# A change to a kernel

A Trainium2 kernel in raw Bass. Each change is traced through the code before it is run; then its result is given, and at the end why.

## The inputs

From the reference program:

~~~python
D_MODEL = 1024
BATCH = 1
SEQ = 128
DEPTH = 2
DEC_BATCH = 1
DEC_SEQ = 512
PAST_LEN = 128
GRID_W = 64
N_EVEN = (DEPTH + 1) // 2
N_ODD = DEPTH // 2
NORM_EPS = 1e-6
GDN_HEADS = 4
GDN_DK = 128
GDN_DV = 128
GDN_CONV_W = 5
GDN_CHUNK = 64
HY_CH = 512
HY_ORDER = 2
HY_CONV_W = 3
HY_EMB = 33
HY_BANDS = (HY_EMB - 1) // 2
HY_FILTER_HIDDEN = 64
HY_DECAY_TARGET = 1e-2
HY_SHORT_DECAY_PCT = 0.3
HY_LONG_DECAY_PCT = 1.5
GQA_HEADS = 4
GQA_KV_HEADS = 2
GQA_HEAD_DIM = 128
MLA_HEADS = 4
MLA_Q_RANK = 256
MLA_KV_RANK = 128
MLA_NOPE_DIM = 128
MLA_ROPE_DIM = 64
MLA_V_DIM = 128
ROPE_THETA = 10000.0
Q_BLOCK = 128
GDN_QK_W = GDN_HEADS * GDN_DK
GDN_W = GDN_HEADS * GDN_DV
EVEN_SPLITS = (GDN_QK_W, GDN_QK_W, GDN_W, 2 * GDN_HEADS, 2 * GDN_HEADS, GDN_W, HY_CH, HY_CH, HY_CH, HY_CH)
EVEN_IN = sum(EVEN_SPLITS)
EVEN_MIX = GDN_W + HY_CH
GQA_W = GQA_HEADS * GQA_HEAD_DIM
GQA_KV_W = GQA_KV_HEADS * GQA_HEAD_DIM
MLA_W = MLA_HEADS * MLA_V_DIM
ODD_IN = sum(ODD_SPLITS)
~~~

The reference program's inputs, by name, type and shape:

~~~text
x_prompt: float32 [1, 128, 1024]
x_sample: float32 [1, 512, 1024]
state_gdn_fwd: float32 [1, 1, 4, 128, 128]
state_gdn_bwd: float32 [1, 1, 4, 128, 128]
cache_gqa_k: float32 [1, 1, 128, 2, 128]
cache_gqa_v: float32 [1, 1, 128, 2, 128]
cache_mla_ckv: float32 [1, 1, 128, 128]
cache_mla_kpe: float32 [1, 1, 128, 64]
c: float32 [1, 1024]
c_ctx: float32 [1024]
mod_w: float32 [2, 1024, 3072]
mod_b: float32 [2, 3072]
pre_norm_g: float32 [2, 1024]
post_norm_g: float32 [2, 1024]
even_in_w: float32 [1, 1024, 4112]
gdn_conv_w: float32 [1, 5, 1536]
gdn_a_log: float32 [1, 2, 4]
gdn_dt_bias: float32 [1, 2, 4]
gdn_norm_g: float32 [1, 128]
hyena_conv_w: float32 [1, 3, 1536]
hyena_conv_b: float32 [1, 1536]
hyena_ffn_w1: float32 [1, 33, 64]
hyena_ffn_b1: float32 [1, 64]
hyena_ffn_w2: float32 [1, 64, 64]
hyena_ffn_b2: float32 [1, 64]
hyena_ffn_w3: float32 [1, 64, 2048]
hyena_sin_freq: float32 [1, 2, 64]
hyena_bias: float32 [1, 2, 512]
even_out_w: float32 [1, 1024, 1024]
odd_in_w: float32 [1, 1024, 2496]
gqa_q_norm_g: float32 [1, 128]
gqa_k_norm_g: float32 [1, 128]
mla_q_norm_g: float32 [1, 256]
mla_q_up: float32 [1, 256, 768]
mla_kv_norm_g: float32 [1, 128]
mla_kv_up: float32 [1, 128, 1024]
odd_out_w: float32 [1, 1024, 1024]
~~~

## The kernel

This version passes the check below. Parts that the changes do not touch are left out, as marked.

~~~python
import math
from contextlib import ExitStack
import numpy as np
import concourse.bass as bass
from concourse import mybir
F32 = mybir.dt.float32
I32 = mybir.dt.int32
ALU = mybir.AluOpType
ACT = mybir.ActivationFunctionType
AXX = mybir.AxisListType.X
P = 128
D = 1024
KD = D // P
LS, LP = 512, 128
NT = (LS + LP) // P
TS = LS // P
TP = TS
TOK = LS + LP
# ... lines 19 to 24 left out
RQ, RKV, ROPE = 256, 128, 64
WC = 256
# ... lines 27 to 31 left out
LEVELS = [16, 32, 64]
# ... lines 33 to 44 left out
FILLS = [("film", 2), ("vectors", 2), ("film2", 2), ("filt0", 2 * NT), row((0, 0)), ("filt1", 2 * NT),
         col((0, 0)), row((0, 1)), row((0, 2))] \
    + SPEC_PAIRS[0:2] + [col((0, 1)), col((0, 2)), row((0, 3))] + SPEC_PAIRS[2:4] + [col((0, 3)), row((0, 4))] \
    + SPEC_PAIRS[4:6] + [col((0, 4)), row((0, 5))] + SPEC_PAIRS[6:7] + [col((0, 5)), row((0, 6))] \
    + SPEC_PAIRS[7:9] + [col((0, 6)), row((0, 7))] + SPEC_PAIRS[9:10] + [col((0, 7))] \
    + [("hT0", 2 * NT)] + with_two("hv0", 0) + with_two("hv1", 2) + with_two("hx10", 4) + [("tr_hv", NT)] \
    + with_two("hx11", 6) + with_two("hx20", 8) \
    + [("tr_hx", NT), ("fft0", 10), ("hx21", 3), ("hg0", 3), ("fft0_back", 5), ("ab", 1), ("fft1", 10), ("hg1", 3),
       ("in_q0", 3), ("fft1_back", 5)] + with_two("in_q1", 10) + [
         ("in_k0", 3), ("cumsum", 1), ("tr_q", NT), ("in_k1", 3), ("in_v0", 3), ("tr_k", NT),
         ("sums01", 4), ("in_v1", 3), ("back", 2 * NT), ("keys01", 4), ("sums23", 4), ("in_z1", 3), ("sums4", 2),
         ("tr_v", NT),
         ("inv0", CHAINS[0]), ("inv0_0", 3 * CHAINS[0]), ("keys2", 2), ("inv0_1", 3 * CHAINS[0]), ("keys3", 2),
         ("inv0_2", 3 * CHAINS[0]), ("keys4", 2), ("in_z0", 3),
         ("inv1", CHAINS[1]), ("inv1_0", 3 * CHAINS[1]), ("inv1_1", 3 * CHAINS[1]), ("inv1_2", 3 * CHAINS[1]),
         ("scan", 10 * NT),
# ... lines 61 to 68 stand in the diff
    start, at = {}, 0
    for name, n in fills:
        start[name] = at
# ... lines 72 to 80 stand in the diff
        n = {"s": 5, "t": 5, "p": 1}[kind] if UNITS[u][0] == "sample" else 1
        table[u] = dict(table[u] or {}, **{kind: at})
        at += n
        if kind == "p" and u in GATE_UNITS:
            table[u]["g"] = at
            at += 2
    return table
def inverse_fills(start):
    sums = {0: start["sums01"], 1: start["sums01"] + 2, 2: start["sums23"], 3: start["sums23"] + 2,
            4: start["sums4"]}
    keys = {0: start["keys01"], 1: start["keys01"] + 2, 2: start["keys2"], 3: start["keys3"], 4: start["keys4"]}
    groups = []
    for n, tiles in enumerate(GROUPS):
        groups.append({"tiles": tiles, "chains": [(t, d) for t in tiles for d in range(2)], "T1": start[f"inv{n}"],
                       "levels": [start[f"inv{n}_{l}"] for l in range(len(LEVELS))]})
    return groups, sums, keys
SCAN = [TP, 0, 1, 2, 3]
NORM_ORDER = [TP, 1, 2, 0, 3]
def constants():
# ... lines 100 to 120 left out
    for name, n in (("", LS), ("_p", LP)):
        order = times if n == LS else np.arange(n)
# ... lines 123 to 130 left out
        out["k_pos" + name] = np.ascontiguousarray(
            np.concatenate([tt, np.cos(f * wpos), -np.sin(f * wpos)], axis=-1).astype(f32)[order].T)
        deltas = np.abs(np.linspace(math.log(1e-2) / 1.5, math.log(1e-2) / 0.3, CH, dtype=f32))
        out["k_window" + name] = np.exp(-tt * deltas[None, :]).astype(f32)[order]
    pos = np.arange(LS)
    parts = []
    for width in (128, ROPE):
# ... lines 138 to 148 left out
def program(nc, a, out, consts):
    start = fill_starts(FILLS)
    ctx = ExitStack()
    with ctx:
        def sb(name, shape, dt=F32):
            return ctx.enter_context(nc.sbuf_tensor(name, shape, dt))
        def sem(name):
            return ctx.enter_context(nc.semaphore(name))
# ... lines 157 to 176 left out
        ssum = sb("ssum", [P, 2, 2, 4])
        nmax = sb("nmax", [P, 2, 4])
        rsum = sb("rsum", [P, 2, 4])
# ... lines 180 to 184 left out
        phase = sb("phase", [P, 28704])
        def view(at, *shape):
            n = int(np.prod(shape))
            v = phase[:, at:at + n]
# ... lines 189 to 240 left out
        base = [[pflat[:, at:at + BASE * n].rearrange("p (h c) -> p h c", h=n) for at in (192, 192 + BASE * n)]
                for n in TH]
        bases = [pflat[:, 192:192 + 2 * BASE * n].rearrange("p (h c) -> p h c", h=2 * n) for n in TH]
        part = [[pflat[:, at:at + BASE * n].rearrange("p (h c) -> p h c", h=n) for at in (576, 768)] for n in TH]
# ... lines 245 to 249 left out
        rr, vn, S, Sp = dec[0], dec[1], gm0[0], gm0[1]
# ... lines 251 to 256 left out
        rope, g_rows = view(7936, TS, 384), view(9472, 3, P)
        q_up, kv_up = view(9856, 2, 768), view(11392, 1024)
        c_k, c_ckv, c_kpe = view(12416, 2 * P), view(12672, P), view(12800, ROPE)
        oq, ok = view(13056, H, TOK), view(15616, 2, TOK + P)
        mqT, ckvT = view(17152, 2, TOK), view(18432, TOK + P)
        qnT, qpT = view(19200, H, TOK), view(21760, H, TOK)
        qpe, knT = view(24320, NT, WC), view(25600, H, TOK + P)
        vm, kpT = hflat[:, 0:3072].rearrange("p (t n) -> p t n", t=NT + 1), hflat[:, 3072:3072 + TOK + P]
        prob = [view(0, H, 640), view(2560, H, 640)]
# ... lines 266 to 323 left out
        kd_ready = sem("kd_ready")
        S_ready = sem("S_ready")
        osq_ready = sem("osq_ready")
        oss_ready = sem("oss_ready")
        orstd_ready = sem("orstd_ready")
        on_ready = sem("on_ready")
        diag_ready = sem("diag_ready")
        ysq_ready = sem("ysq_ready")
        yrstd_ready = sem("yrstd_ready")
        x_ready = sem("x_ready")
        z_ready = sem("z_ready")
        osum_ready = sem("osum_ready")
# ... lines 336 to 342 stand in the diff
        hy_rows = [start[name] for name in ("hv0", "hv1", "hx10", "hx11", "hx20", "hx21")]
        hy_gates = [start["hg0"], start["hg1"]]
        tr_hy = [start["tr_hv"], start["tr_hx"]]
        qkv_f = [start[f"in_{c}{j}"] for c in "qkv" for j in range(2)]
        spec_f = [[start["spec%d" % (5 * o + j // 2)] + j % 2 for j in range(10)] for o in range(2)]
        row_f = {which: start[row(which)[0]] for which in EARLY + LATE + LAST}
        col_f = {which: start[col(which)[0]] for which in EARLY + LATE + LAST}
# ... lines 350 to 356 stand in the diff
        def wait_full(eng, f):
            eng.wait_ge(bank_full[f % BANKS], f // BANKS + 1)
        def wait_free(eng, f):
            if f >= BANKS:
                eng.wait_ge(bank_free[f % BANKS], f // BANKS)
        def wait_drained(eng, f):
            eng.wait_ge(bank_free[f % BANKS], f // BANKS + 1)
        def full(f):
            return bank_full[f % BANKS]
        def free(f):
            return bank_free[f % BANKS]
        def wchunk(i):
# ... lines 369 to 371 left out
        def toks(t):
            return slice(t * P, t * P + P)
        def cols(t):
            return slice(t * P, t * P + P) if t < TS else slice(CMP, CMP + P)
        def halves(ap, b):
            return ap.rearrange("p (h n two b) -> p h n two b", h=H, two=2, b=b)
        def chunk_list():
# ... lines 379 to 401 left out
            for n, c0 in enumerate((GQ0, GQ0 + WC, GK0, GK0 + WC, MQ0, MQ0 + WC)):
                lst.append((odd, c0, WC if n < 5 else RKV + ROPE, start["in_tm"] + NT * n + NT - 1))
            for j, c0 in enumerate((GG0, GG0 + WC, MG0, MG0 + WC)):
                lst.append((odd, c0, WC, start["in_g"] + 3 * j + 2))
            for j in range(4):
                lst.append((a["odd_out_w"][0], WC * j, WC, start["out1"] + NT * j + NT - 1))
# ... lines 408 to 425 left out
        def _(sp):
            for half in range(2):
                at = slice(64 * half, 64 * half + 64)
                sp.dma_start(film_w[at, 258:260], a["hyena_sin_freq"][0].rearrange("l c -> c l")).then_inc(film_col, 16)
                sp.dma_start(film_w[at, 256:257], a["hyena_ffn_b1"][0].rearrange("(c o) -> c o", o=1))\
# ... lines 431 to 447 left out
            sp.dma_start(window[:, 0:TS, :], consts["k_window"].rearrange("(t p) n -> p t n", p=P)).then_inc(window_in, 16)
            sp.dma_start(window[:, TP, :], consts["k_window_p"]).then_inc(window_in, 16)
# ... lines 450 to 456 left out
            sp.dma_start(x[:, 0:TS, :], a["x_sample"][0].rearrange("(t p) d -> p t d", p=P)).then_inc(x_in, 16)
            sp.dma_start(x[:, TP, :], a["x_prompt"][0]).then_inc(x_in, 16)
            for i in range(3, len(chunks)):
                load_chunk(i)
            for t in range(NT):
                sp.wait_ge(x_ready, NT + t + 1)
                dst = out["y_sample"][0, toks(t), :] if t < TS else out["y_prompt"][0]
# ... lines 464 to 466 left out
        def _(pool):
# ... lines 468 to 537 left out
            def root_heads(n):
                pool.wait_ge(oss_ready, n + 1)
                st = slice(4 * NORM_ORDER[n], 4 * NORM_ORDER[n] + 4)
                inverse_roots(stat[:, 1, st], stat[:, 0, st], P, orstd_ready)
            for i, s in enumerate(SCAN):
                for d in range(2):
                    t = s if d == 0 or s == TP else TS - 1 - s
# ... lines 545 to 567 left out
            pool.dma_start(x[:, 0:TS, :], a["x_sample"][0].rearrange("(t p) d -> p t d", p=P)).then_inc(xback_in, 16)
            pool.dma_start(x[:, TP, :], a["x_prompt"][0]).then_inc(xback_in, 16)
# ... lines 570 to 580 left out
            pool.dma_start(rope, consts["k_rope"].rearrange("(t p) n -> p t n", p=P)).then_inc(odd_in, 16)
# ... lines 582 to 584 left out
            pool.dma_start(kv_up, a["mla_kv_up"][0]).then_inc(odd_in, 16)
            pool.dma_start(c_k, a["cache_gqa_k"][0, 0].rearrange("t h d -> t (h d)")).then_inc(odd_in, 16)
            pool.dma_start(c_ckv, a["cache_mla_ckv"][0, 0]).then_inc(odd_in, 16)
            pool.dma_start(c_kpe, a["cache_mla_kpe"][0, 0]).then_inc(odd_in, 16)
            wait_full(pool, start["in_g"] + 11)
            nc.gpsimd.memset(kpT[ROPE:P, :], 0.0).then_inc(wide_zero, 1)
            pool.wait_ge(wide_zero, 1)
            nc.gpsimd.memset(qpT[ROPE:P, :, :], 0.0).then_inc(wide_zero, 1)
            pool.wait_ge(wide_zero, 2)
            pool.wait_ge(onorm_ready, NT)
            wait_drained(pool, start["in_tm"] + 6 * NT - 1)
            pool.dma_start(out["new_gqa_k"][0, 0].rearrange("t h d -> t (h d)"), ztm[:, TP, 2, :]).then_inc(stored, 16)
            pool.dma_start(out["new_gqa_v"][0, 0].rearrange("t h d -> t (h d)"), v_all[:, TP, :]).then_inc(stored, 16)
# ... lines 598 to 604 stand in the diff
                if n == KD:
                    wait_full(pool, units[GATE_UNITS[0]]["g"] + 1)
                nc.gpsimd.tensor_tensor(diag1[:, n % KD, :], ident[:, :],
                                        gcol_l[1][:, n % KD, n // KD:n // KD + 1].broadcast_to([P, P]),
                                        ALU.mult).then_inc(diag_ready, 1)
            for t in range(NT):
                pool.wait_ge(ysq_ready, NT + t + 1)
                inverse_roots(yst[:, 1, t:t + 1], yst[:, 0, t:t + 1], D, yrstd_ready)
        @block.scalar
        def _(act):
            steps = [0]
            def chained(ins):
# ... lines 617 to 619 left out
            def square_x(layer, t):
# ... lines 621 to 626 left out
                nc.scalar.activation(sqs_l[layer], x[:, t, :], ACT.Square, accum_out=stat[:, 0, t:t + 1])\
# ... lines 628 to 664 left out
            def scale_x(t):
                act.wait_ge(rstd_ready, t + 1)
                nc.scalar.activation(x[:, t, :], x[:, t, :], ACT.Copy, scale=stat[:, 1, t:t + 1])\
                    .then_inc(xn_ready, 1)
            act.wait_ge(taps_ready, 4)
            for o in range(2):
# ... lines 671 to 685 left out
                for s, dst in enumerate((specP, specQ)):
                    take_even(spec_f[o][8 + s], dst[o][:, TP, :])
# ... lines 688 to 692 left out
            def modulate_x(layer, tiles):
                for t in tiles:
# ... lines 695 to 698 left out
                    for k in range(4):
                        c = 0 if t < TS else 1
                        ins = nc.scalar.activation(hT[:, k, toks(t)], bank(f)[:, k * P:k * P + P],
                                                   ACT.Identity, bias=modc_l[layer][:, k, c:c + 1],
                                                   scale=acol_l[layer][:, k, c:c + 1])
# ... lines 704 to 746 left out
            chained(nc.scalar.activation(gsm[:, T1, :, :], gsm[:, T1, :, :], ACT.Exp))
            nc.scalar.activation(gsm[:, T1, :, :], gsm[:, T1, :, :], ACT.Ln, bias=1.0)
            nc.scalar.activation(alog, alog, ACT.Exp)
            nc.scalar.activation(gsm[:, BE, :, :], ab[:, :, 8:16], ACT.Exp, scale=-1.0).then_inc(g_act, 1)
# ... lines 751 to 754 left out
            def take_decays(t):
                for d in range(2):
# ... lines 757 to 760 left out
                    for h in range(H):
                        ins = nc.scalar.activation(dec[t % 2][:, d, h * P:h * P + P], bank(f)[:, h * P:h * P + P],
                                                   ACT.Relu, bias=gsm[:, CS, t, 4 * d + h:4 * d + h + 1], scale=-1.0)
                    ins.then_inc(free(f), 1)
                    wait_drained(act, f)
                    nc.scalar.activation(dec[t % 2][:, d, :], dec[t % 2][:, d, :], ACT.Exp, scale=-1.0)\
# ... lines 767 to 771 left out
            nc.scalar.activation(gsm[:, EG, :, :], gsm[:, CS, :, :], ACT.Exp)
            nc.scalar.activation(gsm[:, GL, :, :], gsm[:, TOT, :, :], ACT.Exp)
            nc.scalar.activation(gsm[:, KDF, :, :], gsm[:, KDF, :, :], ACT.Exp).then_inc(g_act, 1)
# ... lines 775 to 783 left out
            chained(nc.scalar.activation(stat[:, 1, :], stat[:, 0, :], ACT.Ln, scale=float(P), bias=eps[:, 1:2]))
            chained(nc.scalar.activation(gsm[:, T3, :, 0:4], gsm[:, T3, :, 0:4], ACT.Ln, bias=eps[:, 0:1]))
            nc.scalar.activation(stat[:, 1, :], stat[:, 1, :], ACT.Exp, scale=-0.5)
            nc.scalar.activation(gsm[:, T3, :, 0:4], gsm[:, T3, :, 0:4], ACT.Exp, scale=-0.5).then_inc(rinv_ready, 1)
            take_rows(qkv_f[5], 11)
            for t in range(NT):
                for n, dst in enumerate((qT, kT)):
                    f = start["back"] + 2 * t + n
                    wait_full(act, f)
                    nc.scalar.activation(dst[:, :, toks(t)], bank(f).rearrange("p (h c) -> p h c", h=H), ACT.Copy)\
# ... lines 794 to 817 left out
            def square_heads(n):
                t = NORM_ORDER[n]
                step = {TP: 0, 1: 3, 2: 3, 0: 4, 3: 4}[t]
# ... lines 821 to 835 left out
            def take_output(layer):
                for j in range(4):
                    for t in range(NT):
# ... lines 839 to 842 left out
                        if j == 3:
# ... lines 844 to 848 left out
                            nc.scalar.activation(sqs, y[:, t, :], ACT.Square, accum_out=yst[:, 0, t:t + 1])\
# ... lines 850 to 863 left out
            for j in range(6):
                for t in range(NT):
                    f = start["in_tm"] + NT * j + t
                    n = WC if j < 5 else RKV + ROPE
# ... lines 868 to 871 left out
            for t in range(NT):
                z = ztm[:, t, :, :].rearrange("p j c -> p (j c)")
                for n in range(8):
# ... lines 875 to 877 left out
                    nc.scalar.activation(pflat[:, lo:lo + w], z[:, lo:lo + w], ACT.Square,
                                         accum_out=ostat[:, 0, t, n:n + 1]).then_inc(z_ready, 1)
            act.wait_ge(osum_ready, 1)
            chained(nc.scalar.activation(ostat[:, 1, :, :], ostat[:, 0, :, :], ACT.Ln))
            nc.scalar.activation(ostat[:, 1, :, :], ostat[:, 1, :, :], ACT.Exp, scale=-0.5).then_inc(oinv_ready, 1)
            for j in range(4):
                take_gates(start["in_g"] + 3 * j, 2 * j)
            for t in range(NT + 1):
                f = start["tr_att"] + 3 * t
                if t < NT:
                    f += 1
                    wait_full(act, f)
                    nc.scalar.activation(ok[:, :, toks(t)], bank(f)[:, 0:2 * P].rearrange("p (h c) -> p h c", h=2),
                                         ACT.Copy)
                    for k in range(2):
                        ins = nc.scalar.activation(mqT[:, k, toks(t)], bank(f)[:, (2 + k) * P:(3 + k) * P], ACT.Copy,
                                                   scale=vec1[:, 97 + k:98 + k])
                    ins.then_inc(free(f), 1)
                    f += 1
                    wait_full(act, f)
                    nc.scalar.activation(ckvT[:, toks(t)], bank(f)[:, 0:P], ACT.Copy)
                    nc.scalar.activation(kpT[0:ROPE, toks(t)], bank(f)[0:ROPE, P:2 * P], ACT.Copy).then_inc(free(f), 1)
                else:
                    wait_full(act, f)
                    nc.scalar.activation(ok[:, :, toks(t)], bank(f)[:, 0:2 * P].rearrange("p (h c) -> p h c", h=2),
                                         ACT.Copy)
# ... lines 904 to 911 stand in the diff
                f = start["q_nope"] + H
                wait_full(act, f)
                nc.scalar.activation(dst[:, :, LS:TOK], bank(f).rearrange("p (h c) -> p h c", h=H), ACT.Copy)\
                    .then_inc(free(f), 1)
            for t in range(NT):
                f = start["q_pe"] + t
# ... lines 918 to 923 stand in the diff
            for g in range(2):
                f = start["k_nope"] + H + g
                wait_full(act, f)
                nc.scalar.activation(knT[:, 2 * g:2 * g + 2, LS:TOK + P],
                                     bank(f).rearrange("p (h c) -> p h c", h=2), ACT.Copy).then_inc(free(f), 1)
            for t in range(NT + 1):
                f = start["v_up"] + t
                wait_full(act, f)
                nc.scalar.activation(vm[:, t, :], bank(f), ACT.Copy).then_inc(free(f), 1)
            for t in range(NT):
                f = start["tr_qpe"] + t
# ... lines 935 to 967 stand in the diff
                    exponentials(u + 2)
                if u in GATE_UNITS:
                    take_gate_rows(units[u]["g"], 2 * GATE_UNITS.index(u), 1)
            take_output(1)
        @block.tensor
        def _(pe):
            def mm(o, l, r, first=True, last=True):
                return nc.tensor.matmul(o, l, r, start=first, stop=last)
            idn = ident[:, :]
            def keep_busy(f, n):
                wait_free(pe, f)
                for _ in range(n):
                    mm(bank(f), idn, masks[:, :])
# ... lines 981 to 1027 left out
            for o in range(2):
                for t in range(NT):
                    for s in range(2):
                        f = start[f"filt{o}"] + 2 * t + s
                        wait_free(pe, f)
                        mm(bank(f), h2[:, toks(t)], w3[:, o, s, :]).then_inc(full(f), 1)
# ... lines 1034 to 1038 left out
            def spectrum(o, j):
# ... lines 1040 to 1043 left out
                parts = [[(cos[0], p[:, 0, :])], [(cos[2], p[:, 2, :])],
# ... lines 1045 to 1049 left out
                         [(dft_p[:, 0:P], p[:, TP, :])], [(dft_p[:, P:2 * P], m[:, TP, :])]][j]
                for n, (table, taps) in enumerate(parts):
                    ins = mm(bank(f), table, taps, n == 0, n == len(parts) - 1)
# ... lines 1053 to 1065 left out
            def turn_x(layer, src):
                for t in range(NT):
                    if layer == 1:
                        for which in {0: LAST[0:2], 1: LAST[2:3], 2: LAST[3:4]}.get(t, ()):
                            gather_modulation(which)
                        keep_busy(turned_f[1][2 * t], (2, 1, 1, 2, 2)[t])
# ... lines 1072 to 1111 left out
            def parity_cols(t):
                return slice(t, LS, 4) if t < TS else cols(t)
# ... lines 1114 to 1124 left out
            for o in range(2):
# ... lines 1126 to 1134 left out
                for s in range(2):
                    wait_free(pe, f)
                    mm(bank(f), dft_p[:, s * P:s * P + P], hy_v[:, TP, :]).then_inc(full(f), 1)
# ... lines 1138 to 1147 left out
                Yp = [YP[:, TP, :], YQ[:, TP, :]]
                pe.wait_ge(YQ_ready, 2 * o + 2)
                if o == 0:
                    for r in (0, 2, 1, 3):
                        pe.wait_ge(Ysum_ready, 1 + r % 2)
                        wait_free(pe, f)
                        for k, part in enumerate((Yc, Ys)):
                            ins = mm(bank(f), idft[:, k, toks(r)], part[r], k == 0, k == 1)
# ... lines 1156 to 1165 left out
                    for t in range(NT):
                        for k in range(KD):
                            ins = mm(bank(f)[:, 16 * t:16 * t + 16], hT[:, k, toks(t)], abw[:, k, :], k == 0, k == KD - 1)
                    ins.then_inc(full(f), 1)
                else:
                    pe.wait_ge(Ysum_ready, 4)
                    for m in range(4):
                        wait_free(pe, f)
                        for r in (0, 2, 1, 3):
                            for k, part in enumerate((Yc, Ys)):
                                ins = mm(bank(f)[:, r:LS:4], part[r][:, m * P:m * P + P], idft[:, k, toks(r)],
# ... lines 1177 to 1197 left out
            def key_products(t):
                for m, other in enumerate((kT, qT)):
                    f = key_f[t] + m
                    wait_free(pe, f)
                    for h in range(H):
                        ins = mm(bank(f)[:, h * P:h * P + P], kT[:, h, toks(t)], other[:, h, toks(t)])
# ... lines 1204 to 1222 left out
            keep_busy(sum_f[0], 5)
# ... lines 1224 to 1226 left out
            keep_busy(start["back"], 4)
# ... lines 1228 to 1238 left out
            keep_busy(start["tr_v"], 2)
            turn_cm(start["tr_v"], v_cm, 12)
            wait_drained(pe, start["back"] + 2 * NT - 1)
            for g in inv_groups:
                chains, nch = g["chains"], len(g["chains"])
                keep_busy(g["T1"], 5 if g is inv_groups[1] else 3)
# ... lines 1245 to 1274 left out
            for i, s in enumerate(SCAN):
                fs = start["scan"] + 10 * i
                St = Sp if s == TP else S
                tt = [s, s if s == TP else TS - 1 - s]
                for d in range(2):
# ... lines 1280 to 1286 left out
                    for h in range(H):
                        ins = mm(bank(fs + d)[:, h * P:h * P + P], kT[:, h, toks(tt[d])], St[:, d, h * P:h * P + P])
                    ins.then_inc(full(fs + d), 1)
                for d in range(2):
                    wait_free(pe, fs + 2 + d)
                    for h in range(H):
                        ins = mm(bank(fs + 2 + d)[:, h * P:h * P + P], qT[:, h, toks(tt[d])],
# ... lines 1294 to 1317 left out
            for n, t in enumerate(NORM_ORDER):
                keep_busy(start["tr_o"] + n, 1)
                pe.wait_ge(on_ready, n + 1)
                turn4(start["tr_o"] + n, lambda h: o_acc[:, t, h * P:h * P + P])
            def project_out(base):
                for j in range(4):
                    i = chunk_of[base + NT * j + NT - 1]
                    wait_chunk(pe, i)
                    for t in range(NT):
                        f = base + NT * j + t
                        wait_free(pe, f)
                        for k in range(KD):
                            ins = mm(bank(f)[:, 0:WC], mix[:, k, toks(t)], wchunk(i)[:, k, :], k == 0, k == KD - 1)
# ... lines 1331 to 1337 left out
            for j in range(6):
                n = WC if j < 5 else RKV + ROPE
                i = chunk_of[start["in_tm"] + NT * j + NT - 1]
                wait_chunk(pe, i)
                for t in range(NT):
# ... lines 1343 to 1347 left out
                    for k in range(KD):
                        ins = mm(bank(f)[:, 0:n], hT[:, k, toks(t)], wchunk(i)[:, k, 0:n], k == 0, k == KD - 1)
# ... lines 1350 to 1353 left out
            for t in range(NT + 1):
                f = start["tr_att"] + 3 * t
                if t < NT:
                    pe.wait_ge(onorm_ready, t + 1)
                    turn4(f, lambda h: ztm[:, t, h // 2, (h % 2) * P:(h % 2) * P + P])
                    turn4(f + 1, lambda h: ztm[:, t, 2 + h // 2, (h % 2) * P:(h % 2) * P + P])
                    wait_free(pe, f + 2)
                    nc.tensor.transpose(bank(f + 2)[:, 0:P], ztm[:, t, 4, 0:P], idn)
                    nc.tensor.transpose(bank(f + 2)[0:ROPE, P:2 * P], ztm[:, t, 4, P:P + ROPE], idn)\
                        .then_inc(full(f + 2), 1)
                else:
                    pe.wait_ge(odd_in, 160)
                    wait_free(pe, f)
                    for h in range(2):
                        nc.tensor.transpose(bank(f)[:, h * P:h * P + P], c_k[:, h * P:h * P + P], idn)
                    nc.tensor.transpose(bank(f)[:, 2 * P:3 * P], c_ckv, idn)
                    nc.tensor.transpose(bank(f)[0:ROPE, 3 * P:4 * P], c_kpe, idn).then_inc(full(f), 1)
# ... lines 1371 to 1376 stand in the diff
                for k in range(2):
                    ins = mm(bank(f), qw[:, k, h, 0:P], mqT[:, k, 0:LS], k == 0, k == 1)
                ins.then_inc(full(f), 1)
            f = start["q_nope"] + H
            wait_free(pe, f)
            for h in range(H):
                for k in range(2):
                    ins = mm(bank(f)[:, h * P:h * P + P], qw[:, k, h, 0:P], mqT[:, k, LS:TOK], k == 0, k == 1)
            ins.then_inc(full(f), 1)
            for t in range(NT):
                f = start["q_pe"] + t
                wait_free(pe, f)
# ... lines 1389 to 1394 stand in the diff
                mm(bank(f), kw[:, h, 0:P], ckvT[:, 0:LS]).then_inc(full(f), 1)
            for g in range(2):
                f = start["k_nope"] + H + g
                wait_free(pe, f)
                for h in range(2):
                    ins = mm(bank(f)[:, h * WC:h * WC + WC], kw[:, 2 * g + h, 0:P], ckvT[:, LS:TOK + P])
                ins.then_inc(full(f), 1)
            for t in range(NT + 1):
                f = start["v_up"] + t
                wait_free(pe, f)
                mm(bank(f), ckvT[:, toks(t)], kw[:, :, P:2 * P]).then_inc(full(f), 1)
            for t in range(NT):
                f = start["tr_qpe"] + t
                if t < TS:
                    pe.wait_ge(qpe_ready, t + 1)
                else:
                    wait_drained(pe, start["q_pe"] + t)
                wait_free(pe, f)
# ... lines 1413 to 1444 stand in the diff
                    turn4(f + k, lambda g: prob[u % 2][:, g, k * P:k * P + P])
            def values(u):
                kind, h0 = UNITS[u]
                n = 5 if kind == "sample" else 1
                f = units[u]["p"]
                wait_free(pe, f)
                wait_drained(pe, units[u]["t"] + n - 1)
                def vals(h, t):
                    return v_all[:, t, (h // 2) * P:(h // 2) * P + P] if h < 4 else vm[:, t, (h - 4) * P:(h - 3) * P]
                if kind == "sample":
                    for k in range(5):
                        ins = mm(bank(f), vals(h0, k if k < TS else NT), probT[u % 2][:, k, :], k == 0, k == 4)
                else:
                    for g in range(4):
                        ins = mm(bank(f)[:, g * P:g * P + P], vals(h0 + g, TP), probT[u % 2][:, 0, g * P:g * P + P])
# ... lines 1460 to 1467 stand in the diff
                    scores(u + 2)
                values(u)
                if u in GATE_UNITS:
                    n = GATE_UNITS.index(u)
                    spread_gates(units[u]["g"], (2 * n, 2 * n + 1), diag1, 16 + 8 * (n + 1))
            wait_drained(pe, units[-1]["p"])
            project_out(start["out1"])
        @block.vector
        def _(dve):
            steps = [0]
            def chained(ins):
                steps[0] += 1
# ... lines 1480 to 1523 left out
            for o in range(2):
                for t in range(NT):
# ... lines 1526 to 1531 left out
                    if t in (0, TP):
# ... lines 1533 to 1578 left out
            def modulate_x(layer):
                for t in range(NT):
                    f = turned_f[layer][2 * t + 1]
                    wait_full(dve, f)
                    for k in range(4, KD):
                        c = 0 if t < TS else 1
                        ins = ts(hT[:, k, toks(t)], bank(f)[:, (k - 4) * P:(k - 4) * P + P],
# ... lines 1586 to 1618 left out
            for o in range(2):
# ... lines 1620 to 1630 left out
                lower, upper = slice(0, 2), slice(2, 4)
# ... lines 1632 to 1662 left out
                tt(YP[:, TP, :], bank(f), specP[o][:, TP, :], ALU.mult)
                tt(YQ[:, TP, :], bank(f), specQ[o][:, TP, :], ALU.mult).then_inc(free(f), 1)
                wait_full(dve, f + 1)
                tt(s0, bank(f + 1), specQ[o][:, TP, :], ALU.mult)
                tt(s1, bank(f + 1), specP[o][:, TP, :], ALU.mult).then_inc(free(f + 1), 1)
                wait_drained(dve, f + 1)
                tt(YP[:, TP, :], YP[:, TP, :], s0, ALU.subtract)
                tt(YQ[:, TP, :], YQ[:, TP, :], s1, ALU.add).then_inc(Y_ready, 1)
# ... lines 1671 to 1674 left out
                if o == 0:
                    for t in (0, 2, 1, 3, TP):
# ... lines 1677 to 1760 left out
            def invert_blocks(n):
# ... lines 1762 to 1774 left out
                for s_ in range(BASE - 1):
                    made = []
                    for d in range(2):
                        e = s_ if d == 0 else BASE - 1 - s_
                        later = slice(e + 1, BASE) if d == 0 else slice(0, e)
# ... lines 1780 to 1783 left out
                    for d in range(2):
                        e = s_ if d == 0 else BASE - 1 - s_
                        later = slice(e + 1, BASE) if d == 0 else slice(0, e)
# ... lines 1787 to 1797 left out
            def merge_level(g, l):
                chains, nch = g["chains"], len(g["chains"])
                fl, b = g["levels"][l], LEVELS[l]
                for m, (t, d) in enumerate(chains):
                    wait_full(dve, fl + m)
                    at = 160 + 64 * (len(LEVELS) * d + l)
                    stt(Xl[t][:, d, :].rearrange("p (h c) -> p h c", h=H),
                        bank(fl + m)[:, 0:256].rearrange("p (h c) -> p h c", h=H), -1.0,
                        levels[:, at:at + 64].unsqueeze(1).broadcast_to([P, H, 64]), ALU.mult, ALU.mult)\
# ... lines 1807 to 1827 left out
            def sum_squares(n):
                dve.wait_ge(osq_ready, n + 1)
                st = slice(4 * NORM_ORDER[n], 4 * NORM_ORDER[n] + 4)
# ... lines 1831 to 1837 left out
            for i, s in enumerate(SCAN):
# ... lines 1839 to 1841 left out
                St = Sp if s == TP else S
                tl = [s, s if s == TP else TS - 1 - s]
# ... lines 1844 to 1889 left out
            for n, t in enumerate(NORM_ORDER):
                f = start["tr_o"] + n
                wait_full(dve, f)
                mv = mix[:, 0:4, toks(t)]
                stt(mv, heads(bank(f)), vec1[:, 96:97], mv, ALU.mult, ALU.mult).then_inc(free(f), 1)
            def post_norm(layer, t):
                dve.wait_ge(yrstd_ready, NT * layer + t + 1)
                chained(stt(y[:, t, :], y[:, t, :], yst[:, 1, t:t + 1], gb_l[layer][:, 0 if t < TS else 1, :],
# ... lines 1898 to 1916 left out
            def rotate(v, n, width, cos, sin):
                b = width // 4
                scratch = pflat[:, 0:n * width]
                def split(ap, heads_):
                    return ap.rearrange("p (h a two b) -> p h a two b", h=heads_, a=2, two=2, b=b)
                def table(ap, i):
                    return ap.rearrange("p (a two b) -> p a two b", a=2, two=2, b=b)[:, :, i, :]\
                        .unsqueeze(1).broadcast_to([P, n, 2, b])
                for i in range(2):
                    ins = tt(split(scratch, n)[:, :, :, i, :], split(v, n)[:, :, :, 1 - i, :], table(sin, i), ALU.mult)
                chained(ins)
                vh = v.rearrange("p (h c) -> p h c", h=n)
                chained(tt(vh, vh, cos.unsqueeze(1).broadcast_to([P, n, width]), ALU.mult))
                return tt(v, v, scratch, ALU.add)
            for t in range(NT):
# ... lines 1932 to 1935 left out
                    if g is not None:
                        chained(ins)
                        chained(tt(v, v, g_rows[:, g, :].unsqueeze(1).broadcast_to([P, n, w]), ALU.mult))
                if t < TS:
                    chained(ins)
                    chained(rotate(z[:, 0:4 * P], 4, P, rope[:, t, 0:P], rope[:, t, P:2 * P]))
                    chained(rotate(z[:, 4 * P:6 * P], 2, P, rope[:, t, 0:P], rope[:, t, P:2 * P]))
                    ins = rotate(z[:, 9 * P:9 * P + ROPE], 1, ROPE, rope[:, t, 2 * P:2 * P + ROPE],
                                 rope[:, t, 2 * P + ROPE:2 * P + 2 * ROPE])
                ins.then_inc(onorm_ready, 1)
                dve.wait_ge(onorm_ready, t + 1)
            for t in range(NT):
# ... lines 1948 to 1958 stand in the diff
                f = units[u]["s"]
                if kind == "sample":
                    wait_full(dve, f)
                    chained(nc.vector.tensor_reduce(smax[:, u % 2, 1, :], heads(bank(f)), AXX, ALU.max))
                    for g in range(4):
                        wait_full(dve, f + 1 + g)
                        chained(nc.vector.tensor_reduce(smax[:, u % 2, 0, g:g + 1], bank(f + 1 + g), AXX, ALU.max))
                        ts(nmax[:, u % 2, g:g + 1], smax[:, u % 2, 0, g:g + 1], smax[:, u % 2, 1, g:g + 1], -scale,
                           ALU.max, ALU.mult).then_inc(max_ready, 1)
                else:
                    wait_full(dve, f)
                    chained(nc.vector.tensor_reduce(smax[:, u % 2, 0, :], heads(bank(f)), AXX, ALU.max))
                    ts(nmax[:, u % 2, :], smax[:, u % 2, 0, :], -scale, None, ALU.mult).then_inc(max_ready, 4)
            def normalise(u):
                kind, h = UNITS[u]
                f = units[u]["s"]
                if kind == "sample":
                    wait_drained(dve, f)
                    chained(tt(ssum[:, u % 2, 1, :], ssum[:, u % 2, 0, :], ssum[:, u % 2, 1, :], ALU.add))
                else:
                    wait_drained(dve, f)
                chained(nc.vector.reciprocal(rsum[:, u % 2, :], ssum[:, u % 2, 1, :]))
                width = 640 if kind == "sample" else P
                for g in range(4):
                    ts(prob[u % 2][:, g, 0:width], prob[u % 2][:, g, 0:width], rsum[:, u % 2, g:g + 1], None,
                       ALU.mult).then_inc(prob_ready, 1)
            def gate_output(u):
                kind, h = UNITS[u]
                f = units[u]["p"]
                wait_full(dve, f)
                if kind == "sample":
# ... lines 1990 to 1999 stand in the diff
                    normalise(u + 2)
                gate_output(u)
            for t in range(NT):
                post_norm(1, t)
_INS = ['x_prompt', 'x_sample', 'state_gdn_fwd', 'state_gdn_bwd', 'cache_gqa_k', 'cache_gqa_v', 'cache_mla_ckv',
        'cache_mla_kpe', 'c', 'c_ctx', 'mod_w', 'mod_b', 'pre_norm_g', 'post_norm_g', 'even_in_w', 'gdn_conv_w',
        'gdn_a_log', 'gdn_dt_bias', 'gdn_norm_g', 'hyena_conv_w', 'hyena_conv_b', 'hyena_ffn_w1', 'hyena_ffn_b1',
        'hyena_ffn_w2', 'hyena_ffn_b2', 'hyena_ffn_w3', 'hyena_sin_freq', 'hyena_bias', 'even_out_w', 'odd_in_w',
        'gqa_q_norm_g', 'gqa_k_norm_g', 'mla_q_norm_g', 'mla_q_up', 'mla_kv_norm_g', 'mla_kv_up', 'odd_out_w']
_OUTS = [('y_prompt', (1, LP, D)), ('y_sample', (1, LS, D)), ('new_gdn_fwd', (1, 1, H, P, P)),
         ('new_gdn_bwd', (1, 1, H, P, P)), ('new_gqa_k', (1, 1, LP, 2, P)), ('new_gqa_v', (1, 1, LP, 2, P)),
         ('new_mla_ckv', (1, 1, LP, RKV)), ('new_mla_kpe', (1, 1, LP, ROPE))]
def kernel(**inputs):
# ... lines 2013 to 2015 left out
    arrays, ins, outs, tables = {}, {}, {}, {}
    for name in _INS:
        v = np.ascontiguousarray(inputs[name])
        arrays[f"in_{name}"] = v
        ins[name] = nc.dram_tensor(f"in_{name}", v.shape, mybir.dt.from_np(v.dtype), kind="ExternalInput").ap()
    for name, v in constants().items():
        arrays[name] = v
        tables[name] = nc.dram_tensor(name, v.shape, F32, kind="ExternalInput").ap()
    for name, shape in _OUTS:
        outs[name] = nc.dram_tensor(f"out_{name}", shape, F32, kind="ExternalOutput").ap()
# ... lines 2026 to 2028 left out
~~~

## The check

Each version is built for the chip and then run in the instruction-level simulator with its race detector on. The run must end, and the outputs must be finite and agree with the reference within bounds. A version can fail by a data race, a semaphore race, a deadlock, NaN or inf, wrong values, a read of memory that it has not written, or a refusal by the build. The simulator fills memory that was never written with NaN and refuses most reads of bytes that still belong to an earlier tile. The race detector takes semaphore waits and drains, with what follows from them, as order. Queue order serves between TensorE's matmuls and transposes, except in the row-tile case below; on another engine it does not order a compute instruction's write after an earlier compute instruction's read, whatever the distance. It also counts as data races, when nothing orders them, two engines on one PSUM bank and 32-partition quadrant, reads included; two matmuls from different row tiles of one tiling mode into one bank and quadrant; and two Pool instructions in which different Q7 cores both read or both write the same 16 partitions, the cores being counted from each operand's start partition. A wait on an engine's compute instruction covers its earlier compute instructions. Most reads of SBUF or PSUM bytes last written under another tensor's name are refused, padding included.

## Change 1, to the kernel above

~~~diff
--- before.py
+++ after.py
@@ -61,8 +61,8 @@
          ("gate0", 4), ("tr_o", NT), ("out0", 4 * NT),
          row(LAST[0]), row(LAST[1]), ("hT1.0", 2), row(LAST[2]), ("hT1.1", 2), row(LAST[3]), ("hT1.2", 6),
          col(LAST[0]), col(LAST[1]), col(LAST[2]), col(LAST[3]), ("in_tm", 6 * NT), ("in_g", 12), ("tr_att", 3 * NT + 1),
-         ("q_nope", 5), ("q_pe", NT), ("k_nope", 6), ("v_up", NT + 1), ("tr_qpe", NT),
-         ("att", 8 * 11 + 2 * 3 + 4), ("out1", 4 * NT)]
+         ("score0", 5), ("q_nope", 5), ("q_pe", NT), ("score1", 5), ("k_nope", 6), ("v_up", NT + 1), ("tr_qpe", NT),
+         ("att", 8 * 11 + 2 * 3 + 4 - 10), ("out1", 4 * NT)]
 UNITS = [("sample", 0), ("sample", 1), ("sample", 2), ("sample", 3), ("prompt", 0),
          ("sample", 4), ("sample", 5), ("sample", 6), ("sample", 7), ("prompt", 4)]
 def fill_starts(fills):
@@ -72,9 +72,10 @@
         at += n
     return start
 GATE_UNITS = (4, 6)
-def unit_fills(at):
-    table = [None] * len(UNITS)
-    order = [("s", 0), ("s", 1)]
+def unit_fills(start):
+    at = start["att"]
+    table = [{"s": start["score%d" % u]} if u < 2 else None for u in range(len(UNITS))]
+    order = []
     for u in range(len(UNITS)):
         order += [("t", u)] + ([("s", u + 2)] if u + 2 < len(UNITS) else []) + [("p", u)]
     for kind, u in order:
@@ -336,7 +337,6 @@
         oinv_ready = sem("oinv_ready")
         onorm_ready = sem("onorm_ready")
         qpe_ready = sem("qpe_ready")
-        cache_out = sem("cache_out")
         wide_zero = sem("wide_zero")
         max_ready = sem("max_ready")
         prob_ready = sem("prob_ready")
@@ -350,7 +350,7 @@
         turned_f = [start["hT0"] + n for n in range(2 * NT)], \
             [start["hT1.%d" % min(n // 2, 2)] + (n % 2 if n < 4 else n - 4) for n in range(2 * NT)]
         inv_groups, sum_f, key_f = inverse_fills(start)
-        units = unit_fills(start["att"])
+        units = unit_fills(start)
         last_tr = [g["levels"][-1] + 3 * len(g["chains"]) - 1 for g in inv_groups]
         def bank(f):
             return ps[:, f % BANKS, :]
@@ -598,7 +598,6 @@
             pool.dma_start(out["new_mla_ckv"][0, 0], ztm[:, TP, 4, 0:RKV]).then_inc(stored, 16)
             pool.dma_start(out["new_mla_kpe"][0, 0], ztm[:, TP, 4, RKV:RKV + ROPE]).then_inc(stored, 16)
             pool.wait_ge(stored, 96)
-            nc.gpsimd.memset(rsum[:, :, :], 0.0).then_inc(cache_out, 1)
             pool.wait_ge(acol_ready, 4)
             wait_full(pool, start["tr_att"] + 3 * NT - 1)
             for n in range(2 * KD):
@@ -904,8 +903,27 @@
                     nc.scalar.activation(ckvT[:, toks(t)], bank(f)[:, 2 * P:3 * P], ACT.Copy)
                     nc.scalar.activation(kpT[0:ROPE, toks(t)], bank(f)[0:ROPE, 3 * P:4 * P], ACT.Copy)\
                         .then_inc(free(f), 1)
+            def exponentials(u):
+                kind, h = UNITS[u]
+                scale = (P if h < 4 else P + ROPE) ** -0.5
+                f = units[u]["s"]
+                if u >= 2:
+                    wait_full(act, units[u - 2]["t"] + (4 if UNITS[u - 2][0] == "sample" else 0))
+                for g in range(4):
+                    act.wait_ge(max_ready, 4 * u + g + 1)
+                    keys = slice(LS, 640) if kind == "sample" else slice(0, P)
+                    if kind == "sample":
+                        nc.scalar.activation(prob[u % 2][:, g, 0:LS], bank(f + 1 + g), ACT.Exp, scale=scale,
+                                             bias=nmax[:, u % 2, g:g + 1], accum_out=ssum[:, u % 2, 0, g:g + 1])\
+                            .then_inc(free(f + 1 + g), 1)
+                    ins = nc.scalar.activation(prob[u % 2][:, g, keys], bank(f)[:, g * P:g * P + P], ACT.Exp,
+                                               scale=scale, bias=nmax[:, u % 2, g:g + 1],
+                                               accum_out=ssum[:, u % 2, 1, g:g + 1])
+                ins.then_inc(free(f), 1)
             for n, dst in ((0, qnT),):
                 for h in range(H):
+                    if h == 3:
+                        exponentials(0)
                     f = start["q_nope"] + h
                     wait_full(act, f)
                     nc.scalar.activation(dst[:, h, 0:LS], bank(f), ACT.Copy).then_inc(free(f), 1)
@@ -918,6 +936,8 @@
                 wait_full(act, f)
                 nc.scalar.activation(qpe[:, t, :], bank(f)[:, 0:WC], ACT.Copy).then_inc(free(f), 1)
             for h in range(H):
+                if h == 3:
+                    exponentials(1)
                 f = start["k_nope"] + h
                 wait_full(act, f)
                 nc.scalar.activation(knT[:, h, 0:LS], bank(f), ACT.Copy).then_inc(free(f), 1)
@@ -935,33 +955,12 @@
                 wait_full(act, f)
                 nc.scalar.activation(qpT[0:ROPE, :, toks(t)], bank(f)[0:ROPE, :].rearrange("p (h c) -> p h c", h=H),
                                      ACT.Copy).then_inc(free(f), 1)
-            def exponentials(u):
-                kind, h = UNITS[u]
-                scale = (P if h < 4 else P + ROPE) ** -0.5
-                f = units[u]["s"]
-                if u >= 2:
-                    wait_full(act, units[u - 2]["t"] + (4 if UNITS[u - 2][0] == "sample" else 0))
-                else:
-                    act.wait_ge(cache_out, 1)
-                for g in range(4):
-                    act.wait_ge(max_ready, 4 * u + g + 1)
-                    keys = slice(LS, 640) if kind == "sample" else slice(0, P)
-                    if kind == "sample":
-                        nc.scalar.activation(prob[u % 2][:, g, 0:LS], bank(f + 1 + g), ACT.Exp, scale=scale,
-                                             bias=nmax[:, u % 2, g:g + 1], accum_out=ssum[:, u % 2, 0, g:g + 1])\
-                            .then_inc(free(f + 1 + g), 1)
-                    ins = nc.scalar.activation(prob[u % 2][:, g, keys], bank(f)[:, g * P:g * P + P], ACT.Exp,
-                                               scale=scale, bias=nmax[:, u % 2, g:g + 1],
-                                               accum_out=ssum[:, u % 2, 1, g:g + 1])
-                ins.then_inc(free(f), 1)
             def take_probT(u):
                 kind, h = UNITS[u]
                 for k in range(5 if kind == "sample" else 1):
                     f = units[u]["t"] + k
                     wait_full(act, f)
                     nc.scalar.activation(probT[u % 2][:, k, :], bank(f), ACT.Copy).then_inc(free(f), 1)
-            exponentials(0)
-            exponentials(1)
             for u in range(len(UNITS)):
                 take_probT(u)
                 if u + 2 < len(UNITS):
@@ -1371,6 +1370,29 @@
             wait_drained(pe, start["tr_att"] + 3 * NT)
             qw = q_up.rearrange("p k (h c) -> p k h c", h=H)
             kw = kv_up.rearrange("p (h c) -> p h c", h=H)
+            def scores(u):
+                kind, h0 = UNITS[u]
+                f = units[u]["s"]
+                def product(o, h, q, keys):
+                    if h < 4:
+                        return mm(o, oq[:, h, q], ok[:, h // 2, keys])
+                    mm(o, qnT[:, h - 4, q], knT[:, h - 4, keys], True, False)
+                    return mm(o, qpT[:, h - 4, q], kpT[:, keys], False, True)
+                if kind == "sample":
+                    wait_free(pe, f)
+                    for g in range(4):
+                        ins = product(bank(f)[:, g * P:g * P + P], h0, toks(g), toks(NT))
+                    ins.then_inc(full(f), 1)
+                    for g in range(4):
+                        wait_free(pe, f + 1 + g)
+                        product(bank(f + 1 + g), h0, toks(g), slice(0, LS)).then_inc(full(f + 1 + g), 1)
+                else:
+                    wait_free(pe, f)
+                    for g in range(4):
+                        ins = product(bank(f)[:, g * P:g * P + P], h0 + g, toks(TP), toks(TP))
+                    ins.then_inc(full(f), 1)
+            wait_drained(pe, start["tr_att"] + 3 * (TS - 1))
+            scores(0)
             for h in range(H):
                 f = start["q_nope"] + h
                 wait_free(pe, f)
@@ -1389,6 +1411,8 @@
                 for k in range(2):
                     ins = mm(bank(f)[:, 0:WC], mqT[:, k, toks(t)], qw[:, k, :, P:P + ROPE], k == 0, k == 1)
                 ins.then_inc(full(f), 1)
+            wait_drained(pe, start["tr_att"] + 3 * TP)
+            scores(1)
             for h in range(H):
                 f = start["k_nope"] + h
                 wait_free(pe, f)
@@ -1413,32 +1437,9 @@
                 for h in range(H):
                     ins = nc.tensor.transpose(bank(f)[0:ROPE, h * P:h * P + P], qpe[:, t, h * ROPE:(h + 1) * ROPE], idn)
                 ins.then_inc(full(f), 1)
-            def scores(u):
-                kind, h0 = UNITS[u]
-                f = units[u]["s"]
-                def product(o, h, q, keys):
-                    if h < 4:
-                        return mm(o, oq[:, h, q], ok[:, h // 2, keys])
-                    mm(o, qnT[:, h - 4, q], knT[:, h - 4, keys], True, False)
-                    return mm(o, qpT[:, h - 4, q], kpT[:, keys], False, True)
-                if kind == "sample":
-                    wait_free(pe, f)
-                    for g in range(4):
-                        ins = product(bank(f)[:, g * P:g * P + P], h0, toks(g), toks(NT))
-                    ins.then_inc(full(f), 1)
-                    for g in range(4):
-                        wait_free(pe, f + 1 + g)
-                        product(bank(f + 1 + g), h0, toks(g), slice(0, LS)).then_inc(full(f + 1 + g), 1)
-                else:
-                    wait_free(pe, f)
-                    for g in range(4):
-                        ins = product(bank(f)[:, g * P:g * P + P], h0 + g, toks(TP), toks(TP))
-                    ins.then_inc(full(f), 1)
             def turn_probabilities(u):
                 kind, h0 = UNITS[u]
                 f = units[u]["t"]
-                if u == 0:
-                    keep_busy(f, 5)
                 pe.wait_ge(prob_ready, 4 * u + 4)
                 n = 5 if kind == "sample" else 1
                 for k in range(n):
@@ -1460,8 +1461,6 @@
                 ins.then_inc(full(f), 1)
             wait_drained(pe, start["tr_qpe"] + NT - 1)
             pe.wait_ge(wide_zero, 2)
-            scores(0)
-            scores(1)
             for u in range(len(UNITS)):
                 turn_probabilities(u)
                 if u + 2 < len(UNITS):
@@ -1948,11 +1947,6 @@
                 f = start["tr_att"] + 3 * t
                 wait_full(dve, f)
                 nc.vector.tensor_copy(oq[:, :, toks(t)], heads(bank(f))).then_inc(free(f), 1)
-            for t in range(TS):
-                wait_drained(dve, start["q_pe"] + t)
-                rotate(qpe[:, t, :], 4, ROPE, rope[:, t, 2 * P:2 * P + ROPE],
-                       rope[:, t, 2 * P + ROPE:2 * P + 2 * ROPE]).then_inc(qpe_ready, 1)
-                dve.wait_ge(qpe_ready, t + 1)
             def maxima(u):
                 kind, h = UNITS[u]
                 scale = (P if h < 4 else P + ROPE) ** -0.5
@@ -1990,10 +1984,15 @@
                     tt(mix[:, h, 0:LS], bank(f), mix[:, h, 0:LS], ALU.mult).then_inc(free(f), 1)
                 else:
                     tt(mix[:, h:h + 4, LS:TOK], heads(bank(f)), mix[:, h:h + 4, LS:TOK], ALU.mult).then_inc(free(f), 1)
-            dve.wait_ge(cache_out, 1)
             for u in range(2):
                 maxima(u)
                 normalise(u)
+                if u == 0:
+                    for t in range(TS):
+                        wait_drained(dve, start["q_pe"] + t)
+                        rotate(qpe[:, t, :], 4, ROPE, rope[:, t, 2 * P:2 * P + ROPE],
+                               rope[:, t, 2 * P + ROPE:2 * P + 2 * ROPE]).then_inc(qpe_ready, 1)
+                        dve.wait_ge(qpe_ready, t + 1)
             for u in range(len(UNITS)):
                 if u + 2 < len(UNITS):
                     maxima(u + 2)
~~~

### Trace

1. The diff, hunk by hunk.
 - FILLS: adds `score0` (5) before `q_nope` and `score1` (5) after `q_pe`; `att` shrinks by 10.
 - `unit_fills`: units 0 and 1 take "s" from those names, and `order` starts empty.
 - `cache_out`: the semaphore, the Pool memset of `rsum`, and its waits on ScalarE and VectorE go.
 - ScalarE: `exponentials` is defined earlier; `exponentials(0)` runs before `q_nope` h=3, `exponentials(1)` before `k_nope` h=3.
 - TensorE: `scores` is defined earlier; `scores(0)` precedes `q_nope`, `scores(1)` follows `q_pe`, each after a new `wait_drained`; one `keep_busy` goes.
 - VectorE: the four `qpe` rotations move between `normalise(0)` and `maxima(1)`.

2. Fill counts. Eight sample units need 5+5+1, two prompt units 1+1+1, and two gates 2 each: 88+6+4=98. Ten score fills leave, so 88 remain, matching the constant. `table` holds a dict for u<2 and None otherwise; `dict(table[u] or {}, ...)` accepts both. The order within `att` is t0, s2, p0, t1, s3, p1 and so on, which is TensorE's loop order. FILLS order outside `att` equals the new issue order: scores(0), q_nope, q_pe, scores(1), k_nope, v_up, tr_qpe. Numbering is consistent.

3. Can the bank ring deadlock? Let s be `start["score0"]`. The key-slice product reading `ok[toks(NT)]` uses s; the others use s+1..s+4. `q_nope` uses s+5..s+9, `q_pe` s+10..s+14, score1 s+15..s+19, `k_nope` s+20..s+25, `v_up` s+26..s+31, `tr_qpe` s+32..s+36. The eight banks implied by `BANKS` (PSUM has eight) give these reuses:
 - q_nope h=0,1,2 sit on s+5..s+7, beside score0. h=3 is s+8, the bank of s, freed by the last instruction of `exponentials(0)`. ScalarE runs that just before taking h=3.
 - s+9 to s+12 reuse s+1..s+4, also freed there.
 - k_nope h=0..2 (s+20..s+22) reuse q_pe fills s+12..s+14, already taken by ScalarE. h=3 is s+23, the bank of s+15, freed by `exponentials(1)`, again just before.
 The insertion at h==3 is exactly where the ring needs it.

4. Does VectorE close a cycle? It runs the `oq` copies, then `maxima(0)` (needs score0 full) and `normalise(0)` (needs s drained). The rotations need q_pe drained; ScalarE reaches q_pe after `exponentials(0)` without needing further VectorE work. `maxima(1)` needs score1, which TensorE issues without `qpe_ready`. `exponentials(1)` needs `max_ready` 5..8. `tr_qpe` needs `qpe_ready` 1..4, raised before `maxima(1)`. No cycle.

5. Are the operands of `scores(0)` ready? `oq` for t=0..3 is written by VectorE with `.then_inc(free(f), 1)`; the new `wait_drained(pe, start["tr_att"] + 3 * (TS - 1))` covers t=3 and the earlier ones. `ok`, including tile NT, is ScalarE's, covered by the existing `wait_drained(pe, start["tr_att"] + 3 * NT)`. The prompt unit needs `oq` tile TP; `wait_drained(... 3 * TP)` stands before `scores(1)`. Units 0 and 1 have h<4, so `qnT`, `qpT`, `knT` and `kpT` are not read early; `wide_zero` and the `tr_qpe` drain still precede `scores(2)`. Each bank's free increments are separated by `wait_free`, so no new wait has competing increments.

6. Does dropping `cache_out` let `prob` overwrite what the stores still read? `prob` occupies phase columns 0..5119. The definition of `ztm` is left out, but its indexing gives 5 slots of 256 per tile, so tile TP starts 5120 columns in. If `ztm` lies in `phase`, at any start from column 0 up, `ztm[:, TP]` is outside `prob`. `v_all` is read by `values` after `prob` is written in the passing code, so it cannot lie there. The stores read only `ztm[:, TP, ...]` and `v_all[:, TP, :]`; no overlap with `prob` follows.

7. Does `prob` overwrite tiles 0..3 of `ztm` too early? Their last readers are the `tr_att` transposes. `exponentials(0)` waits `max_ready`, raised after VectorE's `wait_full` on score0, which TensorE issued after all of `tr_att`. ScalarE's own earlier reads of `z` reach it back through `z_ready`, VectorE's norms and `onorm_ready`. Ordered.

8. `probT` is another buffer that used to sit behind `cache_out`, and its definition is left out. The printed views make 7936..13055 (rope, g_rows, q_up, kv_up, caches) exactly 5120 columns, the size of two `probT` slots; this is only a fit. In that placement the last readers are rotations and TensorE up-projections. `take_probT(0)` waits for the t fill, issued after TensorE passed `qpe_ready` 1..4 and all projections, so that order holds. Overlap with `ztm[:, TP]` is not shown by any printed line.

9. Does the rotation's scratch `pflat[:, 0:256]` hit live `prob[0]`? `pflat` is also scratch for rotating `ztm` and for ScalarE's squares, and its definition is left out. The inverse code slices it by hand with `rearrange` rather than `view`, and nothing printed places it in `prob`'s columns. If it shared bytes with `probT`, the `qpe_ready` chain of step 8 would order it. The verdict cannot rest on an unseen alias.

10. Remaining state. `rsum` is wholly written by `reciprocal` before each read, so the memset is not needed as initialisation, and its removal also removes a Pool-to-VectorE ordering need. `ssum` comes from both accumulator outputs and is read after `wait_drained(dve, f)`, whose increment rides the last activation. ScalarE reads bank f only after VectorE's maximum over it, and bank f+1+g after its `max_ready` count; no two engines share a bank. `keep_busy` raised no semaphore. All moved instructions keep their operand kinds: PSUM reads by ScalarE and VectorE only, SBUF writes, TensorE into PSUM.

11. Weighing: the ring, the new drains and the semaphore counts all close. The riskiest access is the early write of `prob` without `cache_out`; the `ztm[:, TP]` offset of 5120 against `prob`'s end at 5120 closes it, with a small doubt left for the unprinted `pflat` and `probT`. The forecast is a pass.

Verdict before the run: it passes the check (chance of passing: 83 in 100).

### Result

The version passed the check. It also gave the right result on a Trainium2 chip.

## Why change 1 passed

A near version failed with a data race:

~~~text
RaceCondition: Single-core race (core 0)
READ(phase) without proper synchronization with prior op WRITE(phase) which is DVE instruction #935, but this READ is only synchronized with DVE instructions through #934.
Prior Instruction I-7392 : DVE TensorCopy wait:S[bank_full7]>=60 out=[dt.float32@phase_set+13440:[[28704, 128], [640, 4], [1, 128]]] in=[dt.float32@ps_set+3584:[[4096, 128], [1, 512]]]  update:S[bank_free7]++1
[cut]
~~~

From that version to this one:

~~~diff
--- before.py
+++ after.py
@@ -338,5 +338,4 @@
         onorm_ready = sem("onorm_ready")
         qpe_ready = sem("qpe_ready")
-        cache_out = sem("cache_out")
         wide_zero = sem("wide_zero")
         max_ready = sem("max_ready")
@@ -600,5 +599,4 @@
             pool.dma_start(out["new_mla_kpe"][0, 0], ztm[:, TP, 4, RKV:RKV + ROPE]).then_inc(stored, 16)
             pool.wait_ge(stored, 96)
-            nc.gpsimd.memset(rsum[:, :, :], 0.0).then_inc(cache_out, 1)
             pool.wait_ge(acol_ready, 4)
             wait_full(pool, start["tr_att"] + 3 * NT - 1)
@@ -1394,4 +1392,5 @@
                         ins = product(bank(f)[:, g * P:g * P + P], h0 + g, toks(TP), toks(TP))
                     ins.then_inc(full(f), 1)
+            wait_drained(pe, start["tr_att"] + 3 * (TS - 1))
             scores(0)
             for h in range(H):
@@ -1413,4 +1412,5 @@
                     ins = mm(bank(f)[:, 0:WC], mqT[:, k, toks(t)], qw[:, k, :, P:P + ROPE], k == 0, k == 1)
                 ins.then_inc(full(f), 1)
+            wait_drained(pe, start["tr_att"] + 3 * TP)
             scores(1)
             for h in range(H):
~~~

The weak point is the first block of `scores(0)`. Its four products read `oq[:, h, q]` with `toks(g)` for g = 0 to 3, and VectorE writes those tiles in the `oq` copies.

Recounted with eight banks (the message shows 4096 PSUM columns to a partition and a fill of 512), `tr_att` has 16 fills, so score0's first fill is `tr_att`+16. Its `wait_free` covers only `tr_att`+8, a ScalarE fill. The copy of tile 3 frees `tr_att`+9, which `wait_free` asks for only at the next fill, after the block has read tile 3. The copy of tile 2 (`tr_att`+6) was already covered by fill `tr_att`+14.

The near version's message fits. The TensorCopy writes column 13440 = 13056 + 384, which is `oq` tile 3, and the read is ordered only through the preceding VectorE instruction. The reader is not named; likely it is the g = 3 product.

`wait_drained(pe, start["tr_att"] + 3 * (TS - 1))` waits for exactly that copy. The rule, from the check's text and the message, is that a read on another engine must follow, through semaphore waits and drains with what follows from them, the completion of the compute instruction that wrote or of a later compute instruction on the writer's engine. Before the change, `scores(0)` stood behind the `tr_qpe` transposes and their `qpe_ready` waits, which VectorE raised after the copies.

The trace in hindsight. The forecast was right. Step 5 decided it: it names the VectorE writer of `oq` and the drain that covers tile 3. It did not show that ring waits alone miss that copy, and step 11 ranked the `prob` write without `cache_out` as riskiest, where the near run broke on `oq`. One count in step 8 is false: the views it names (rope to `c_kpe`) end at column 12863 and make 4928 columns, and only the distance from `rope` at 7936 to `oq` at 13056 is 5120; nothing in the verdict hangs on it. The other counts hold: 98 - 10 = 88 fills, s+8 on the bank of s, s+23 on that of s+15.

Steps 8 and 9 rested on left-out placements of `probT` and `pflat`; step 6 on the left-out layout of `ztm`. The pass leaves no race there that the simulator found, and the chip gave the right result.

To carry over. When a TensorE block is moved ahead of waits that used to cover its operands, check each operand tile's last writer against the waits before the block's first read; a `wait_free` on a bank ring may reach that writer only one fill later.
